# A change to a kernel

A Trainium2 kernel in raw Bass. Each change is traced through the code before it is run; then its result is given, and at the end why.

## The inputs

From the reference program:

~~~python
D_MODEL = 1024
BATCH = 1
SEQ = 1024
DEPTH = 1
N_META = 16
NORM_EPS = 1e-6
RWKV_HEADS = 16
RWKV_HEAD_DIM = 64
RWKV_WIDTH = RWKV_HEADS * RWKV_HEAD_DIM
DECAY_LORA = 64
AAA_LORA = 64
GATE_LORA = 128
RWKV_GN_EPS = 64e-5
RWKV_COLS = 3 * RWKV_WIDTH + DECAY_LORA + AAA_LORA + GATE_LORA
DIFF_HEADS = 8
DIFF_HEAD_DIM = 64
DIFF_V_DIM = 2 * DIFF_HEAD_DIM
DIFF_QK_WIDTH = DIFF_HEADS * 2 * DIFF_HEAD_DIM
DIFF_V_WIDTH = DIFF_HEADS * DIFF_V_DIM
DIFF_COLS = 2 * DIFF_QK_WIDTH + DIFF_V_WIDTH
ROPE_THETA = 500000.0
ROPE_DIM = DIFF_HEAD_DIM // 4
Q_BLOCK = 128
GATE_COLS = 2 * D_MODEL
IN_COLS = RWKV_COLS + DIFF_COLS + GATE_COLS
N_GROUPS = 4
EXPERTS_PER_GROUP = 8
N_EXPERTS = N_GROUPS * EXPERTS_PER_GROUP
TOP_K = 2
EXPERT_FF = 512
MOE_BLOCK = 128
kernel_name = 'hybrid_rwkv7_diffattn_hmoe'
~~~

The reference program's inputs, by name, type and shape:

~~~text
x: float32 [1, 1024, 1024]
meta_tokens: float32 [16, 1024]
norm1_w: float32 [1, 1024]
w_in: float32 [1, 1024, 8448]
rwkv_mu: float32 [1, 3328]
rwkv_w0: float32 [1, 1024]
rwkv_w2: float32 [1, 64, 1024]
rwkv_a0: float32 [1, 1024]
rwkv_a2: float32 [1, 64, 1024]
rwkv_g2: float32 [1, 128, 1024]
rwkv_k_k: float32 [1, 1024]
rwkv_k_a: float32 [1, 1024]
rwkv_r_k: float32 [1, 16, 64]
rwkv_ln_w: float32 [1, 1024]
rwkv_ln_b: float32 [1, 1024]
q_norm_w: float32 [1, 64]
k_norm_w: float32 [1, 64]
lambda_q1: float32 [1, 64]
lambda_k1: float32 [1, 64]
lambda_q2: float32 [1, 64]
lambda_k2: float32 [1, 64]
diff_subln_w: float32 [1, 128]
w_branch_rwkv: float32 [1, 1024, 1024]
w_branch_diff: float32 [1, 1024, 1024]
w_out: float32 [1, 1024, 1024]
norm2_w: float32 [1, 1024]
router_group_w: float32 [1, 1024, 4]
router_group_b: float32 [1, 4]
router_expert_w: float32 [1, 1024, 32]
router_expert_b: float32 [1, 32]
expert_w_gate: float32 [1, 32, 1024, 512]
expert_w_up: float32 [1, 32, 1024, 512]
expert_w_down: float32 [1, 32, 512, 1024]
~~~

## The kernel

This version passes the check below. Parts that the changes do not touch are left out, as marked.

~~~python
import math
from contextlib import ExitStack
import numpy as np
import concourse.bass as bass
from concourse import mybir
F32 = mybir.dt.float32
F32R = mybir.dt.float32r
I32 = mybir.dt.int32
BF16 = mybir.dt.bfloat16
U32 = mybir.dt.uint32
ALU = mybir.AluOpType
ACT = mybir.ActivationFunctionType
AX = mybir.AxisListType
META, SEQ, D = 16, 1024, 1024
T = META + SEQ
TT = 104
NT = T // TT
KD = D // 128
# ... lines 19 to 21 left out
RWKV_COLS = 3 * D + LW + LA + LG
RT = RWKV_COLS // 128
GT = 2 * D // 128
DH, DD = 8, 64
DIFF_COL = RWKV_COLS
GATE_COL = RWKV_COLS + 3 * D
ROPE, THETA = DD // 4, 500000.0
OPEN = 16
# ... lines 30 to 34 left out
    def __init__(self, eng, sem, start=0):
        self.eng, self.sem, self.n = eng, sem, start
    def __call__(self, ins):
        self.n += 1
        ins.then_inc(self.sem, 1)
        self.eng.wait_ge(self.sem, self.n + OPEN)
def scope(nc, st):
    def sb(name, shape, dt=F32):
        return st.enter_context(nc.sbuf_tensor(name, shape, dt))
    def ps(name, shape):
        return st.enter_context(nc.psum_tensor(name, shape, F32))
    sems = []
    def sem(name, first=OPEN):
# ... lines 48 to 57 stand in the diff
def constants(nc, c):
    with ExitStack() as st:
        sb, ps, sem, begin = scope(nc, st)
        zeroed = sem("ident_zeroed")
        block = begin()
        @block.gpsimd
        def _(pool):
            nc.gpsimd.memset(c.eps[:], EPS).then_inc(zeroed, 1)
            nc.gpsimd.memset(c.ident[:], 0.0).then_inc(zeroed, 1)
            pool.wait_ge(zeroed, 2 + OPEN)
            nc.gpsimd.affine_select(out=c.ident[:], in_=c.ident[:], compare_op=ALU.not_equal, fill=1.0,
                                    base=0, pattern=[[-1, 128]], channel_multiplier=1).then_inc(zeroed, 1)
            pool.wait_ge(zeroed, 3 + OPEN)
def norm1(nc, c):
    with ExitStack() as st:
        sb, ps, sem, begin = scope(nc, st)
        h = sb("n1_h", [TT, NT, D])
        sq = sb("n1_sq", [TT, D])
# ... lines 76 to 78 left out
        w = sb("n1_w", [TT, D])
        pt = ps("n1_pt", [128, 4, 2, 512])
        w_in = sem("n1_w_in")
        h_in = [sem(f"n1_h_in{t}") for t in range(NT)]
# ... lines 83 to 85 left out
        block = begin()
        here = lambda t: slice(t * TT, (t + 1) * TT)
        @block.gpsimd
        def _(pool):
            for x in (c.uH, c.uL):
                nc.gpsimd.memset(x[:, :, T:TP].bitcast(F32), 0.0).then_inc(padded, 1)
            pool.wait_ge(padded, 2 + OPEN)
# ... lines 93 to 95 left out
        def _(sp):
            sp.dma_start(h[0:META, 0, :], c.meta_tokens).then_inc(h_in[0], 16)
            sp.dma_start(h[META:TT, 0, :], c.x[0, 0:TT - META, :]).then_inc(h_in[0], 16)
            sp.dma_start(w[:], c.norm1_w.to_broadcast([TT, D])).then_inc(w_in, 16)
            for t in range(1, NT):
                sp.dma_start(h[:, t, :], c.x[0, t * TT - META:(t + 1) * TT - META, :]).then_inc(h_in[t], 16)
        @block.scalar
        def _(act):
            def spread(t):
                act.wait_ge(h_in[t], (32 if t == 0 else 16) + OPEN)
                nc.scalar.activation(sq[:], h[:, t, :], ACT.Square, accum_out=ms[:, t:t + 1]).then_inc(sq_done, 1)
                act.wait_ge(sq_done, t + 1 + OPEN)
                nc.scalar.activation(rs[:, t:t + 1], ms[:, t:t + 1], ACT.Sqrt, bias=c.eps[0:TT, :], scale=1.0 / D).then_inc(rs_done, 1)
            spread(0)
            spread(1)
            for t in range(NT):
                if t + 2 < NT:
                    spread(t + 2)
                act.wait_ge(t_done, t + 1 + OPEN)
                nc.scalar.copy(wide(c.uH, t), turned(t)).then_inc(high, 1)
        @block.vector
        def _(dve):
            def normed(t):
                dve.wait_ge(rs_done, t + 1 + OPEN)
                nc.vector.reciprocal(ri[:, t:t + 1], rs[:, t:t + 1]).then_inc(ri_done, 1)
                dve.wait_ge(ri_done, t + 1 + OPEN)
                nc.vector.scalar_tensor_tensor(out=h[:, t, :], in0=h[:, t, :], scalar=ri[:, t:t + 1], in1=w[:],
                                               op0=ALU.mult, op1=ALU.mult).then_inc(u_done, 1)
            dve.wait_ge(w_in, 16 + OPEN)
            normed(0)
            normed(1)
            for t in range(NT):
                if t + 2 < NT:
                    normed(t + 2)
                dve.wait_ge(high, t + 1 + OPEN)
                nc.vector.tensor_tensor(wide(c.uL, t), turned(t), wide(c.uH, t), ALU.subtract).then_inc(low, 1)
            dve.wait_ge(low, NT + OPEN)
        @block.tensor
        def _(pe):
            for t in range(NT):
                pe.wait_ge(u_done, t + 1 + OPEN)
                if t >= 4:
                    pe.wait_ge(low, t - 3 + OPEN)
                for k in range(KD):
                    last = nc.tensor.transpose(pt[:, t % 4, k // 4, (k % 4) * TT:(k % 4 + 1) * TT],
                                               h[:, t, k::KD], c.ident[0:TT, 0:TT])
                last.then_inc(t_done, 1)
# ... lines 143 to 147 left out
def project_recurrent(nc, c):
    with ExitStack() as st:
        sb, ps, sem, begin = scope(nc, st)
# ... lines 151 to 183 left out
        zero = sb("pf_zero", [SLOTS, D])
# ... lines 185 to 192 left out
        zeroed, cleared, head_in = sem("pf_zeroed"), sem("pf_cleared"), sem("pf_head_in")
# ... lines 194 to 202 left out
        block = begin()
        half = lambda h: slice(64 * h, 64 * h + 64)
# ... lines 205 to 223 left out
        def _(pool):
            tt = nc.gpsimd.tensor_tensor
            nc.gpsimd.memset(zero[:], 0.0).then_inc(zeroed, 1)
            for p in range(NF):
                pool.wait_ge(prep_act, ac(p, "Pi"))
                pool.wait_ge(prep_dve, dv(p, "kp"))
                tt(kh[:], kp[:], Pi[:], ALU.mult).then_inc(prep_pool, 1)
                pool.wait_ge(prep_dve, dv(p, "kk"))
                pool.wait_ge(wide_read["wa"], 6 * p + 6 + OPEN)
                if p > 0:
                    pool.wait_ge(stored[BHAT], 16 * p + OPEN)
                tt(b_[:], kk[:], a[:, p % 2, :], ALU.mult).then_inc(prep_pool, 1)
                pool.wait_ge(prep_pool, po(p, "b"))
                tt(b_[:], b_[:], Pi[:], ALU.mult).then_inc(prep_pool, 1)
        @block.sync
        def _(sp):
# ... lines 240 to 264 left out
            for j, src in enumerate((mu[:, 0:D], mu[:, D:2 * D], mu[:, 2 * D:3 * D], c.rwkv_w0, c.rwkv_a0,
# ... lines 266 to 268 left out
            sp.dma_start(rows_[NF * NP:NF * NP + 2, :], row(mu[:, 3 * D:RWKV_COLS])).then_inc(consts, 16)
            load_lora(0)
            load_lora(1)
            for n in range(2, NTILE + 1):
                if n == 8:
                    sp.wait_ge(zeroed, 1 + OPEN)
                    for x in range(NE, NBLK):
                        sp.dma_start(c.yD[x * SLOTS:(x + 1) * SLOTS, :], zero[:]).then_inc(cleared, 16)
# ... lines 277 to 290 left out
            sp.wait_ge(cleared, 16 * OVER + OPEN)
# ... lines 292 to 295 left out
        def _(pe):
            def wide_piece(kind, p, j):
# ... lines 298 to 314 left out
                elif kind == "wa":
# ... lines 316 to 324 left out
                    for h in range(2):
                        last = mm(wide[:, h, 0:hi - lo_], wa[half(h), p % 2, :], lo[half(h), 0, lo_:hi], start=True, stop=True)
# ... lines 327 to 337 left out
            def multiply(n):
# ... lines 339 to 343 left out
                for k in range(KD):
                    for j, (ww, uu) in enumerate(((wH, c.uH), (wH, c.uL), (wL, c.uH))):
# ... lines 346 to 367 left out
        def _(act):
# ... lines 369 to 377 left out
            def decay_and_rate(p):
                for j, (lo_, hi) in enumerate(PIECES):
# ... lines 380 to 407 left out
            def gate(p):
                for j, (lo_, hi) in enumerate(PIECES):
# ... lines 410 to 422 left out
            for n in range(NTILE):
# ... lines 424 to 438 left out
                elif j == 1:
                    roots(p, (2,))
                    gate(p)
# ... lines 442 to 444 left out
        def _(dve):
# ... lines 446 to 510 left out
            for h in range(2):
                nc.vector.memset(ones[half(h), half(h)], 1.0).then_inc(made, 1)
# ... lines 513 to 549 left out
def project_heads(nc, c):
    NB = 2 * D // 512
    G = 512 // DD
    with ExitStack() as st:
        sb, ps, sem, begin = scope(nc, st)
# ... lines 555 to 589 left out
        block = begin()
        w_v = c.w_in.rearrange("o (p k) f -> p (o k) f", k=KD)
        U = 2 * NT
# ... lines 593 to 595 left out
        def _(sp):
            for j, src in enumerate((c.q_norm_w, c.k_norm_w)):
                sp.dma_start(nw[:, j, :], src.to_broadcast([TT, DD])).then_inc(tables, 16)
            sp.dma_start(cos[:], c.rope_cos).then_inc(tables, 16)
            sp.dma_start(sin[:], c.rope_sin).then_inc(tables, 16)
            with sp.Fori(0, NB + 1) as i:
                sp.wait_ge(low, KD * i + KD + OPEN)
                sp.dma_start(w[:], w_v[:, :, bass.ds(i * 512 + DIFF_COL + 512, 512)]).then_inc(w_ready, 16)
        def multiply(pe, b, t, slot, blk=None):
            for k in range(KD):
                if blk is not None:
                    pe.wait_ge(low, KD * blk + k + 1 + OPEN)
                for j, (uu, ww) in enumerate(((c.uH, wH), (c.uH, wL), (c.uL, wH))):
# ... lines 609 to 619 left out
        def _(pe):
            def turn(i, u):
                pe.wait_ge(roped, U * i + u + 1 + OPEN)
                pe.wait_ge(staged, U * i + u - 1 + OPEN) if u >= 2 else pe.wait_ge(staged, U * i + OPEN)
                for k in range(4):
                    last = nc.tensor.transpose(tp[:, u % 2, k * TT:(k + 1) * TT],
                                               qn[:, u % 2, k * 128:(k + 1) * 128], c.ident[0:TT, 0:TT])
                last.then_inc(turned, 1)
            with pe.Fori(0, NI) as i:
                for u in range(U):
                    b, t = divmod(u, NT)
                    pe.wait_ge(normed, U * i + u - 1 + OPEN) if u >= 2 else pe.wait_ge(normed, U * i + OPEN)
                    multiply(pe, b, t, u % 2, 2 * i + b if t == 0 else None)
                    if u >= 1:
                        turn(i, u - 1)
                turn(i, U - 1)
            pe.wait_ge(normed, QK + OPEN)
            for u in range(U):
                b, t = divmod(u, NT)
                if u >= 2:
                    pe.wait_ge(v_copied, u - 1 + OPEN)
                multiply(pe, b, t, u % 2, 2 * NI + b if t == 0 else None)
        @block.scalar
        def _(act):
            def stage(i, u):
# ... lines 645 to 650 left out
                if t == NT - 1:
                    act.wait_ge(staged, U * i + u + 1 + OPEN)
                    act.dma_start(c.qkT[bass.ds(8 * i + 4 * b, 4)].rearrange("k p t -> p k t"),
# ... lines 654 to 656 left out
            with act.Fori(0, NI) as i:
# ... lines 658 to 685 left out
        def _(dve):
# ... lines 687 to 691 left out
            for part in range(2):
                with dve.Fori(part * (NI // 2), (part + 1) * (NI // 2)) as i:
# ... lines 694 to 716 left out
        def _(pool):
            pool.wait_ge(tables, 64 + OPEN)
            with pool.Fori(0, NI) as i:
                ch = Chain(pool, rope_step, 3 * U * i)
                for u in range(U):
                    b, t = divmod(u, NT)
                    pool.wait_ge(normed, U * i + u + 1 + OPEN)
                    q3 = qn[:, u % 2, :].rearrange("p (g d) -> p g d", g=G)
                    h = ROPE // 2
                    cs = cos[:, t, :].unsqueeze(1).to_broadcast([TT, G, ROPE])
                    sn = sin[:, t, :].unsqueeze(1).to_broadcast([TT, G, ROPE])
                    ch(nc.gpsimd.tensor_tensor(ra[:], q3[:, :, 0:ROPE], cs, ALU.mult))
                    ch(nc.gpsimd.tensor_tensor(rb[:, :, 0:h], q3[:, :, h:ROPE], sn[:, :, 0:h], ALU.mult))
                    ch(nc.gpsimd.tensor_tensor(rb[:, :, h:ROPE], q3[:, :, 0:h], sn[:, :, h:ROPE], ALU.mult))
                    nc.gpsimd.tensor_tensor(q3[:, :, 0:ROPE], ra[:], rb[:], ALU.add).then_inc(roped, 1)
                    pool.wait_ge(roped, U * i + u + 1 + OPEN)
def attention(nc, c):
    with ExitStack() as st:
        sb, ps, sem, begin = scope(nc, st)
# ... lines 736 to 780 left out
        block = begin()
        NU = DH * NS
        NG2 = 2 * GT
# ... lines 784 to 800 left out
        def _(sp):
            def load_w(g):
                if g >= 2:
                    sp.wait_ge(gw_low, g - 1 + OPEN)
                sp.dma_start(w[:, g % 2], c.w_in.rearrange("o (p k) f -> p (o k) f", k=KD)[:, :, GATE_COL + g * 128:GATE_COL + (g + 1) * 128]).then_inc(gw_in[g % 2], 16)
# ... lines 806 to 817 left out
            def store_gate(x):
                sp.wait_ge(g_copied, x + 1 + OPEN)
                sp.dma_start(c.pT[RT + x // 2, :, META + x % 2 * 512:META + (x % 2 + 1) * 512], gev[:, x % 2, :]).then_inc(g_stored[x % 2], 16)
            load_w(0)
            load(0)
            load_w(1)
            for j, src in enumerate((c.lambda_q1, c.lambda_k1, c.lambda_q2, c.lambda_k2)):
                sp.dma_start(lams[:, j, :], src.to_broadcast([TS, DD])).then_inc(tables, 16)
            load(1)
# ... lines 827 to 836 stand in the diff
                sp.wait_ge(stored[s], 16 * NU // 2 + OPEN)
                sp.wait_ge(g_stored[s], 16 * GT + OPEN)
        @block.gpsimd
        def _(pool):
            nc.gpsimd.memset(maskf[:], 0.0).then_inc(mask_made, 1)
            pool.wait_ge(mask_made, 1 + OPEN)
            nc.gpsimd.affine_select(out=maskf[:], in_=maskf[:], compare_op=ALU.is_ge, fill=-3.0e38,
                                    base=0, pattern=[[-1, TS]], channel_multiplier=1).then_inc(mask_made, 1)
        @block.tensor
        def _(pe):
            filled = [0]
            def fill(n):
                for m in range(filled[0], min(filled[0] + n, NG2 * FIRST)):
                    x, step = divmod(m, FIRST)
                    kk, j = divmod(step, 3)
                    g, half = divmod(x, 2)
                    if step == 0:
                        pe.wait_ge(g_copied, x + OPEN)
                        if half == 0:
                            pe.wait_ge(gw_low, g + 1 + OPEN)
                    ww, uu = ((wH, c.uH), (wH, c.uL), (wL, c.uH))[j]
                    last = nc.tensor.matmul(bank[:, GATE:GATE + 512], ww[:, g % 2, kk, :],
                                            uu[:, kk, META + half * 512:META + (half + 1) * 512],
# ... lines 860 to 863 left out
            def score(u, n, p):
                lo, hi = p
                s, t = u // NS % 2, u % NS
                half = slice(64 * n, 64 * n + 64)
                at = place(u, n)
                return nc.tensor.matmul(bank[:, at + lo:at + hi], q[half, s, META + t * TS:META + (t + 1) * TS],
                                        k[half, s, lo:hi], start=True, stop=hi <= keys(u) - TS)
            def masked(u, n):
                first, at = keys(u) - TS, place(u, n)
                for lo, hi in pieces(u, n):
                    if hi > first:
                        cut = max(lo, first)
                        last = nc.tensor.matmul(bank[:, at + cut:at + hi], identb[:], mask[:, cut - first:hi - first],
# ... lines 877 to 891 left out
            def turn(u, g):
                if g == 0:
                    pe.wait_ge(mixed, u + 1 + OPEN)
                for x, j in enumerate(groups(u)[g]):
# ... lines 896 to 898 left out
            def times(u, g):
# ... lines 900 to 903 left out
                for x, j in enumerate(groups(u)[g]):
# ... lines 905 to 930 left out
        def _(dve):
# ... lines 932 to 976 left out
            for u in range(NU + 1):
# ... lines 978 to 986 left out
                if u % 4 == 2 and u // 4 + 2 < GT:
                    gate_split(u // 4 + 2)
        @block.scalar
        def _(act):
# ... lines 991 to 1016 left out
            for u in range(NU + 1):
# ... lines 1018 to 1025 left out
                if u % 4 == 2 and u // 4 + 2 < GT:
# ... lines 1027 to 1029 left out
def rwkv(nc, c):
    with ExitStack() as st:
        sb, ps, sem, begin = scope(nc, st)
# ... lines 1033 to 1074 left out
        block = begin()
        mm, tr = nc.tensor.matmul, nc.tensor.transpose
        half = lambda h: slice(64 * h, 64 * h + 64)
# ... lines 1078 to 1085 left out
        GN_MID = {"sum0": "dve", "sum1": "dve", "mean": "dve", "sub": "pool", "sq": "pool", "var0": "dve", "var1": "dve",
                  "std": "act", "rin": "dve", "nrm": "pool", "t0": "pe", "e0": "act", "t1": "pe", "e1": "act", "t2": "pe",
                  "e2": "act", "add": "pool", "gate": "pool"}
        GN_END = dict(GN_MID, sub="dve", sq="act", nrm="dve", add="dve", gate="dve")
# ... lines 1090 to 1094 left out
        def round_(r):
# ... lines 1096 to 1101 left out
            for k, n in enumerate((2, 6, 7, 8, 9, 10, 11, 12, 13)):
# ... lines 1103 to 1115 left out
        SPREAD = {"sum0": 0, "sum1": 1, "mean": 1, "sub": 1, "sq": 1, "var0": 6, "var1": 7, "std": 8, "rin": 9, "nrm": 9,
                  "t0": 13, "e0": 13, "t1": 14, "e1": 14, "t2": 15, "e2": 15, "add": 15, "gate": 15}
# ... lines 1118 to 1138 left out
        def _(sp):
# ... lines 1140 to 1145 left out
            def load_rest(p):
                z = p % 2
                if p >= 2:
                    sp.wait_ge(*gn_at(p - 2, "gate"))
                for dst, j in ((bon, BONUS), (g, GATED)):
                    sp.dma_start(dst[:, z], c.rwD[p, j]).then_inc(e_in[z], 16)
            def store(p):
                sp.wait_ge(*gn_at(p, "gate"))
# ... lines 1154 to 1168 left out
        def _(pe):
            def masked(ch):
# ... lines 1171 to 1175 left out
                for j in range(2):
                    for h in range(2):
                        last = mm(bank[0:TT, h, 2 * j * TT:(2 * j + 2) * TT].rearrange("p (a t) -> p a t", a=2),
                                  bk[half(h), z, j, cols], kr[half(h), z, :, cols], start=True, stop=True)
                last.then_inc(m_done, 1)
            def solve(ch, n):
# ... lines 1182 to 1185 left out
                if n == 2:
                    if ch >= 2:
                        pe.wait_ge(*at_dve(ch - 2, 13))
                    for h in range(2):
                        last = mm(bank[0:TT, bx + h, 0:TT], kr[half(h), z, 0, cols], bk[half(h), z, 0, cols], start=True, stop=True)
# ... lines 1191 to 1244 left out
            def seq(ch, q):
                p, z, cols = place(ch)
                t, m, s = ch % NT, ch % MS, ch % TS4
                vv = lambda h: tok[:, s, 2, half(h)]
# ... lines 1249 to 1259 left out
                elif q == 2:
                    pe.wait_ge(seq_act, 4 * ch + 1 + OPEN)
                    for h in range(2):
                        last = mm(o(1, h), Qf[:, s, h, :], R[:, half(h)], start=True, stop=True)
                elif q == 3:
                    pe.wait_ge(*at_dve(ch, 13))
                    pe.wait_ge(seq_act, 4 * ch + 2 + OPEN)
                    for h in range(2):
                        last = mm(o(0, h), Gf[:, s, h, :], R2[:, half(h)], start=True, stop=True)
# ... lines 1269 to 1274 left out
                else:
                    if t < NT - 1:
                        pe.wait_ge(seq_add, added(ch))
                    for h in range(2):
                        mm(o(2, h), M4[:, m, h, 1, :], Uu[:, half(h)], start=(t == 0 or h == 0), stop=False, skip_group_check=t > 0)
# ... lines 1280 to 1377 left out
        def _(pool):
            def solve(ch, n):
                ln = ch % 2
                eye = c.ident[0:TT, 0:TT].unsqueeze(1).to_broadcast([TT, 2, TT])
                if n == 6:
                    pool.wait_ge(m_read, ch + 1 + OPEN)
                    if ch >= 2:
                        pool.wait_ge(*at_dve(ch - 2, 9))
                    nc.gpsimd.tensor_tensor(Q[:, ln, 0], M4[:, ch % MS, :, 0, :], eye, ALU.add).then_inc(spool[ln], 1)
            def norm(p, name):
                if who(p)[name] == "pool":
                    norm_wide(nc.gpsimd, p, name).then_inc(gn["pool"], 1)
            walk({"solve": solve, "gn": norm})
        @block.vector
        def _(dve):
# ... lines 1393 to 1465 left out
            for h in range(2):
                nc.vector.memset(ones[half(h), half(h)], 1.0).then_inc(made, 1)
# ... lines 1468 to 1472 left out
NE = NG * EG
FF = 512
SLOTS = 128
OVER = 2 * SEQ // (SLOTS + 1)
NBLK = NE + OVER
BIG = 1.0e30
TS = 128
NS = SEQ // TS
def three(nc, out, aH, aL, bH, bL, first, last):
    nc.tensor.matmul(out, aH, bH, start=first, stop=False)
    nc.tensor.matmul(out, aL, bH, start=False, stop=False)
    return nc.tensor.matmul(out, aH, bL, start=False, stop=last)
def merge_branches(nc, c):
    with ExitStack() as st:
        sb, ps, sem, begin = scope(nc, st)
# ... lines 1488 to 1490 left out
        stage = sb("mb_stage", [128, 2, D])
# ... lines 1492 to 1502 left out
        y_in = [sem(f"mb_y_in{k}") for k in range(KD)]
# ... lines 1504 to 1509 left out
        w_high, w_low = sem("mb_w_high"), sem("mb_w_low")
        o_squared, ms_done, rs_done, ri_done = (sem("mb_" + n) for n in ("o_squared", "ms_done", "rs_done", "ri_done"))
        o_normed, o_turned, o_high, o_low = (sem("mb_o_" + n) for n in ("normed", "turned", "high", "low"))
        product, opened, gated, summed = sem("mb_product"), sem("mb_opened"), sem("mb_gated"), sem("mb_summed")
        block = begin()
# ... lines 1515 to 1517 left out
        def _(sp):
            def load_w(q):
                src = (c.w_branch_rwkv, c.w_branch_diff)[q // KD]
                if q >= 2:
                    sp.wait_ge(w_low, q - 1 + OPEN)
                i = q % KD
                sp.dma_start(w[:, q % 2], src.rearrange("o (k p) f -> p (o k) f", p=128)[:, :, i * 128:(i + 1) * 128]).then_inc(w_in[q % 2], 16)
# ... lines 1525 to 1537 left out
            load_w(0)
            for k in range(KD):
                sp.dma_start(c.mT[:, k, :], c.yrT[k, :, META:]).then_inc(y_in[k], 16)
            load_w(1)
# ... lines 1542 to 1546 left out
            for q in range(NU):
# ... lines 1548 to 1552 left out
                if q + 2 < NU:
                    load_w(q + 2)
                    load_g(q + 2)
        @block.tensor
        def _(pe):
            def unit(q):
                aH, aL = (yH, yL) if q < KD else (oH, oL)
                pe.wait_ge(w_low, q + 1 + OPEN)
# ... lines 1561 to 1590 left out
        def _(act):
# ... lines 1592 to 1616 left out
            for k in range(KD):
                act.wait_ge(y_in[k], 16 + OPEN)
# ... lines 1619 to 1639 left out
        def _(dve):
            tt = nc.vector.tensor_tensor
            def w_split(q):
                dve.wait_ge(w_high, q + 1 + OPEN)
                tt(wL[:, q % 2], w[:, q % 2], wH[:, q % 2], ALU.subtract).then_inc(w_low, 1)
# ... lines 1645 to 1664 left out
            def gate(q):
# ... lines 1666 to 1673 left out
                else:
                    if q > KD:
                        dve.wait_ge(summed, i + OPEN)
                    tt(split(part[:]), src, g, ALU.mult).then_inc(gated, 1)
                    dve.wait_ge(gated, q + 1 + OPEN)
                    tt(c.mT[:, i, :], c.mT[:, i, :], part[:], ALU.add).then_inc(summed, 1)
# ... lines 1680 to 1690 left out
            for q in range(NU):
# ... lines 1692 to 1697 left out
                gate(q)
# ... lines 1699 to 1702 left out
def output_and_route(nc, c):
    NR = NG + NE
    with ExitStack() as st:
        sb, ps, sem, begin = scope(nc, st)
# ... lines 1707 to 1710 left out
        n2 = sb("or_n2", [TS, D])
        h = sb("or_h", [TS, 2, D])
        sq = sb("or_sq", [TS, D])
# ... lines 1714 to 1716 left out
        u = sb("or_u", [TS, 2, D])
# ... lines 1718 to 1720 left out
        h_in = [sem(f"or_h_in{s}") for s in range(2)]
# ... lines 1722 to 1734 left out
        block = begin()
        @block.sync
        def _(sp):
            for s in range(2):
                sp.dma_start(h[:, s, :], c.x[0, s * TS:(s + 1) * TS, :]).then_inc(h_in[s], 16)
            sp.dma_start(n2[:], c.norm2_w.to_broadcast([TS, D])).then_inc(w_in, 16)
            sp.dma_start(wr[:, :, 0:NG], c.router_group_w.rearrange("o (k p) e -> p (o k) e", p=128)).then_inc(w_in, 16)
            sp.dma_start(wr[:, :, NG:NR], c.router_expert_w.rearrange("o (k p) e -> p (o k) e", p=128)).then_inc(w_in, 16)
            for t in range(NS):
                s, m = t % 2, t // 2
                if t >= 2:
                    sp.wait_ge(normed, t - 1 + OPEN)
                    sp.wait_ge(h_out[s], 16 * m + OPEN)
                    sp.dma_start(h[:, s, :], c.x[0, t * TS:(t + 1) * TS, :]).then_inc(h_in[s], 16)
                sp.wait_ge(added, t + 1 + OPEN)
                sp.dma_start(c.h2D[t], h[:, s, :]).then_inc(h_out[s], 16)
                sp.wait_ge(normed, t + 1 + OPEN)
                sp.dma_start(c.u2D[t * TS:(t + 1) * TS, :], u[:, s, :]).then_inc(u_out[s], 16)
            for s in range(2):
                sp.wait_ge(h_out[s], 16 * NS // 2 + OPEN)
                sp.wait_ge(u_out[s], 16 * NS // 2 + OPEN)
# ... lines 1756 to 1794 left out
        def _(dve):
# ... lines 1796 to 1802 left out
            for t in range(NS):
                s = t % 2
                dve.wait_ge(product, t + 1 + OPEN)
                dve.wait_ge(h_in[s], 16 * (t // 2 + 1) + OPEN)
# ... lines 1807 to 1818 left out
        def _(act):
# ... lines 1820 to 1832 left out
            for t in range(NS):
# ... lines 1834 to 1839 left out
                nc.scalar.activation(rs[:, s:s + 1], ms[:, s:s + 1], ACT.Sqrt, bias=c.eps[:],
                                     scale=1.0 / D).then_inc(rs_done, 1)
# ... lines 1842 to 1848 left out
def dispatch(nc, c):
    with ExitStack() as st:
        sb, ps, sem, begin = scope(nc, st)
# ... lines 1852 to 1863 left out
        ob = sb("di_ob", [128, OVER, NE])
        obi = sb("di_obi", [128, 1, OVER])
        of = sb("di_of", [128, 2, OVER])
# ... lines 1867 to 1881 left out
        cleared = sem("di_cleared", 0)
        scattered = [sem(f"di_scattered{j}", 0) for j in range(2)]
        block = begin()
        @block.sync
        def _(sp):
            sp.dma_start(bias[:, 0:NG], c.router_group_b.to_broadcast([TS, NG])).then_inc(b_in, 16)
            sp.dma_start(bias[:, NG:], c.router_expert_b.to_broadcast([TS, NE])).then_inc(b_in, 16)
            for s in range(2):
                for dst, src in zip((c.wgu[:, s, 0], c.wgu[:, s, 1], c.wd[:, s]), expert_weights(c, s)):
                    sp.dma_start(dst, src).then_inc(first_in, 16)
            sp.wait_ge(first_in, 96 + OPEN)
        @block.gpsimd
        def _(pool):
# ... lines 1895 to 1898 left out
            nc.gpsimd.iota(obi[:], pattern=[[0, 1], [1, OVER]], base=0, channel_multiplier=0,
# ... lines 1900 to 1911 left out
            for t in range(NS):
                for j in range(2):
                    if t >= 1:
                        pool.wait_ge(scattered[j], 16 * t)
                    pool.indirect_dma_start(c.slotD, bass.IndirectOffsetOnAxis(ap=c.sidx[:, j, t:t + 1], axis=0),
# ... lines 1917 to 1920 left out
        def _(act):
            act.wait_ge(shifted, 1 + OPEN)
            nc.scalar.activation(ge[:], ge[:], ACT.Exp).then_inc(g_exp, 1)
            act.wait_ge(shifted, 2 + OPEN)
            nc.scalar.activation(sm[:, E2, :], sm[:, DF, :], ACT.Exp).then_inc(e2_exp, 1)
        @block.tensor
        def _(pe):
            pe.wait_ge(o_ready, 1 + OPEN)
            pe.wait_ge(made, 9 + OPEN)
            flat = lambda x: x.rearrange("p t e -> p (t e)")
            nc.tensor.matmul(pR[:, 0:NS * NE], lt[:], flat(O[:]), start=True, stop=False)
            nc.tensor.matmul(pR[:, 0:NS * NE], ones[:, 0:TS], flat(pre[:]), start=False, stop=True)
            nc.tensor.matmul(pC[:, 0:NE], ones[:], O[:, NS - 1, :], start=True, stop=False)
            nc.tensor.matmul(pC[:, 0:NE], ones[:], pre[:, NS - 1, :], start=False, stop=True).then_inc(ranked, 1)
        @block.vector
        def _(dve):
# ... lines 1937 to 1944 left out
            def first_max(vals, n, m, idx, oh, over):
                ch(red(r(m), vals, AX.X, ALU.max))
                ch(tt(oh, vals, over(r(m)), ALU.is_lt))
                ch(nc.vector.scalar_tensor_tensor(out=oh, in0=oh, scalar=1000.0, in1=iot(n), op0=ALU.mult, op1=ALU.add))
                ch(red(r(idx), oh, AX.X, ALU.min))
                ch(tt(oh, iot(n), over(r(idx)), ALU.is_equal))
# ... lines 1951 to 1965 left out
            dve.sem_inc(o_ready, 1)
# ... lines 1967 to 1971 left out
            ch(nc.vector.reciprocal(c.gate[:, 0, :], r(DEN)))
            ch(tt(c.gate[:, 1, :], c.gate[:, 0, :], r(E2), ALU.mult))
# ... lines 1974 to 1990 left out
            for j, oh in enumerate((oh1, oh2)):
                ch(tt(t2[:], slot[:], oh[:], ALU.mult))
                ch(red(sf[:, j, :], t2[:], AX.X, ALU.add))
                nc.vector.tensor_copy(c.sidx[:, j, :], sf[:, j, :]).then_inc(slots_done, 1)
            ch(tt(ob[:], nov[:, INC, :].unsqueeze(1).to_broadcast([128, OVER, NE]),
                  obi[:, 0, :].unsqueeze(2).to_broadcast([128, OVER, NE]), ALU.is_le))
# ... lines 1997 to 1999 left out
            ch(nc.vector.tensor_copy(c.over[:], of[0:1, :, :]))
def expert_weights(c, e):
    return [w.rearrange("o e (p k) f -> (o e) p k f", k=k)[bass.ds(e, 1)].rearrange("o p k f -> (o p) k f")
            for w, k in ((c.expert_w_gate, KD), (c.expert_w_up, KD), (c.expert_w_down, FF // 128))]
def experts(nc, c):
    with ExitStack() as st:
        sb, ps, sem, begin = scope(nc, st)
        wgu, wd = c.wgu, c.wd
        idx = sb("ex_idx", [SLOTS, 2], U32)
        x = sb("ex_x", [SLOTS, 2, D])
        xTH = sb("ex_xTH", [128, 2, KD, SLOTS], F32R)
        xTL = sb("ex_xTL", [128, 2, KD, SLOTS], F32R)
        sg = sb("ex_sg", [SLOTS, FF])
        hid = sb("ex_hid", [SLOTS, FF])
        hTH = sb("ex_hTH", [128, FF // 128, SLOTS], F32R)
        hTL = sb("ex_hTL", [128, FF // 128, SLOTS], F32R)
        y = sb("ex_y", [SLOTS, 2, D])
        wH = sb("ex_wH", [128, 2, KD * FF], F32R)
        wL = sb("ex_wL", [128, 2, KD * FF], F32R)
        bank = ps("ex_bank", [128, 8, 512])
        idx_in = [sem(f"ex_idx_in{s}", 0) for s in range(2)]
# ... lines 2021 to 2027 stand in the diff
        y_moved = sem("ex_y_moved")
        y_out = [sem(f"ex_y_out{s}") for s in range(2)]
        block = begin()
        FK = FF // 128
        HALF = KD * FF // 2
        GATE_BANK = (2, 7)
        UP_BANK = 3
        G, U, DN = range(3)
        rank = lambda j, n: 3 * n + (-1, 1, 3)[j]
        ORANK = 3 * NE
        def raw(j, s):
            return (wgu[:, s, j].rearrange("p k f -> p (k f)") if j < 2 else wd[:, s].rearrange("p k f -> p (k f)"))
        def load(sp, j, s, e):
            dst = wgu[:, s, j] if j < 2 else wd[:, s]
            sp.dma_start(dst, expert_weights(c, e)[j]).then_inc(w_in[j][s], 16)
        @block.sync
        def _(sp):
            def reload(j, s, n, r):
                sp.wait_ge(w_low, 2 * r + 2 + OPEN)
                load(sp, j, s, n + 2)
            reload(G, 0, 0, 0)
            with sp.Fori(0, NE // 2 - 2) as i:
                for s in range(2):
                    n = 2 * i + s
                    reload(U, s, n, rank(U, n))
                    reload(G, 1 - s, n + 1, rank(G, n + 1))
                    reload(DN, s, n, rank(DN, n))
            n = NE - 4
            reload(U, 0, n, rank(U, n))
            reload(G, 1, n + 1, rank(G, n + 1))
# ... lines 2058 to 2073 stand in the diff
                pool.dma_start(idx[:, s:s + 1], c.slotD[bass.ds(n * SLOTS, SLOTS), :].bitcast(U32)).then_inc(idx_in[s], 16)
                pool.wait_ge(idx_in[s], 16 * times + 16)
                pool.sem_inc(asked, 1)
                pool.indirect_dma_start(x[:, s, :], None, c.u2D, bass.IndirectOffsetOnAxis(ap=idx[:, s:s + 1], axis=0)).then_inc(gathered[s], 16)
            with pool.Fori(0, NE // 2) as i:
                for s in range(2):
# ... lines 2080 to 2090 stand in the diff
            return nc.tensor.matmul(out, aH, bL, start=False, stop=last)
        def turn_x(pe, s, n, times):
            pe.wait_ge(gathered[s], 16 * times + 16)
            pe.wait_ge(x_low, n + OPEN)
            for k in range(KD):
                last = nc.tensor.transpose(bank[:, k // 4, (k % 4) * 128:(k % 4 + 1) * 128], x[:, s, k::KD], c.ident[:])
            last.then_inc(x_turned, 1)
        def into_hidden(pe, out, s, r, w):
            for h in range(2):
                pe.wait_ge(w_low, 2 * r + h + 1 + OPEN)
# ... lines 2101 to 2104 left out
        def gate(pe, s, n, r, w):
# ... lines 2106 to 2116 left out
        def project(pe, n, r, w):
            pe.wait_ge(h_low, n + 1 + OPEN)
            pe.wait_ge(y_moved, n + OPEN)
            for h in range(2):
                pe.wait_ge(w_low, 2 * r + h + 1 + OPEN)
                for k in range(2 * h, 2 * h + 2):
                    for o in range(2):
                        cols = slice(k * D + o * 512, k * D + (o + 1) * 512)
# ... lines 2125 to 2128 left out
        def _(pe):
            turn_x(pe, 0, 0, 0)
            turn_x(pe, 1, 1, 0)
            gate(pe, 0, 0, 0, 0)
            up(pe, 0, 0, rank(U, 0), 1)
            with pe.Fori(0, NE // 2 - 1) as i:
                for s in range(2):
                    n = 2 * i + s
                    gate(pe, 1 - s, n + 1, rank(G, n + 1), s)
                    turn_h(pe, n)
                    turn_x(pe, s, n + 2, i + 1)
                    project(pe, n, rank(DN, n), 1 - s)
                    up(pe, 1 - s, n + 1, rank(U, n + 1), s)
            n = NE - 2
            gate(pe, 1, n + 1, rank(G, n + 1), 0)
            turn_h(pe, n)
            project(pe, n, rank(DN, n), 1)
            up(pe, 1, n + 1, rank(U, n + 1), 0)
# ... lines 2147 to 2154 stand in the diff
                    gate(pe, 0, n + NE, r, 0)
# ... lines 2156 to 2161 stand in the diff
                act.wait_ge(w_in[j][s], 16 * times + OPEN)
                act.wait_ge(w_used, free + OPEN)
                part = slice(h * HALF, (h + 1) * HALF)
                nc.scalar.copy(wH[:, w, part], raw(j, s)[:, part]).then_inc(w_high, 1)
            def split(j, s, h, r, w, times):
                high(j, s, h, r, w, times, 2 * (r - 2) + h + 1)
            def move_x(s, n):
                act.wait_ge(x_turned, n + 1 + OPEN)
                nc.scalar.copy(xTH[:, s].rearrange("p (b k) t -> p b (k t)", b=2), bank[:, 0:2, :]).then_inc(x_high, 1)
            def open_gate(s, n, r):
# ... lines 2172 to 2177 left out
            def move_y(s, n, times, r):
# ... lines 2179 to 2182 left out
                act.dma_start(c.yD[bass.ds(n * SLOTS, SLOTS), :], y[:, s, :]).then_inc(y_out[s], 16)
# ... lines 2184 to 2194 left out
            with act.Fori(0, NE // 2 - 1) as i:
# ... lines 2196 to 2205 left out
                    for h in range(2):
                        split(DN, 1 - s, h, rank(DN, n + 1), s, i + s)
            n, i = NE - 2, NE // 2 - 1
            split(U, 1, 0, rank(U, n + 1), 0, i)
            move_h(n)
            split(U, 1, 1, rank(U, n + 1), 0, i)
            open_gate(1, n + 1, rank(G, n + 1))
            move_y(0, n, i, rank(DN, n))
            for h in range(2):
                split(DN, 1, h, ORANK - 1, 1, i)
# ... lines 2216 to 2223 stand in the diff
                    for h in range(2):
                        high(G, 0, h, r, 0, n + NE // 2, 2 * r)
                    for h in range(2):
                        high(U, 0, h, r + 1, 1, n + NE // 2, 2 * r)
                    for h in range(2):
                        high(DN, 0, h, r + 2, 0, n + NE // 2, 2 * r + 2)
                    open_gate(0, n + NE, r)
                    move_h(n + NE)
# ... lines 2232 to 2237 stand in the diff
        def _(dve):
            def low(j, s, h, r, w):
                dve.wait_ge(w_high, 2 * r + h + 1 + OPEN)
                part = slice(h * HALF, (h + 1) * HALF)
                nc.vector.tensor_tensor(wL[:, w, part], raw(j, s)[:, part], wH[:, w, part], ALU.subtract).then_inc(w_low, 1)
            def low_x(s, n):
                dve.wait_ge(x_high, n + 1 + OPEN)
                flat = lambda t: t[:, s].rearrange("p (b k) t -> p b (k t)", b=2)
                nc.vector.tensor_tensor(flat(xTL), bank[:, 0:2, :], flat(xTH), ALU.subtract).then_inc(x_low, 1)
            def low_h(n):
# ... lines 2248 to 2268 left out
            with dve.Fori(0, NE // 2 - 1) as i:
# ... lines 2270 to 2276 left out
                        low(G, s, h, rank(G, n + 2), 1 - s)
                    low(DN, 1 - s, 0, rank(DN, n + 1), s)
                    mix(1 - s, n + 1, rank(U, n + 1))
                    low(DN, 1 - s, 1, rank(DN, n + 1), s)
            n = NE - 2
            low_h(n)
            for h in range(2):
                low(U, 1, h, rank(U, n + 1), 0)
            low(DN, 1, 0, ORANK - 1, 1)
            mix(1, n + 1, rank(U, n + 1))
# ... lines 2287 to 2294 stand in the diff
                    for j in range(3):
                        for h in range(2):
# ... lines 2297 to 2346 stand in the diff
    c.meta_tokens = ins["meta_tokens"]
    c.norm1_w = ins["norm1_w"]
    c.w_in = ins["w_in"]
    c.rwkv_mu = ins["rwkv_mu"]
    c.rwkv_w0 = ins["rwkv_w0"]
    c.rwkv_w2 = ins["rwkv_w2"]
    c.rwkv_a0 = ins["rwkv_a0"]
    c.rwkv_a2 = ins["rwkv_a2"]
    c.rwkv_g2 = ins["rwkv_g2"]
# ... lines 2356 to 2385 left out
    c.vD = dram("s_v", [NT, TT, D])
    c.yrT = dram("s_yrT", [KD, 128, T])
    c.h2D = dram("s_h2", [NS, TS, D])
    c.u2D = dram("s_u2", [SEQ, D])
    c.slotD = dram("s_slot", [NBLK * SLOTS, 1], I32)
    c.yD = dram("s_y", [NBLK * SLOTS, D])
    c.oD = dram("s_o", [NS, TS, D])
    c.pT = dram("s_pT", [RT + GT, 128, T])
    c.rwD = dram("s_rw", [NF, 7, 128, T])
    with ExitStack() as st:
        sb = lambda name, shape, dt=F32: st.enter_context(nc.sbuf_tensor(name, shape, dt))
# ... lines 2397 to 2399 left out
        c.gate = sb("gate", [TS, 2, NS])
        c.sidx = sb("sidx", [TS, 2, NS], U32)
        c.over = sb("over", [1, 2, OVER], I32)
# ... lines 2403 to 2405 left out
        with ExitStack() as st2:
# ... lines 2407 to 2413 left out
            if upto >= 3 and not skip_at:
                attention(nc, c)
        if upto >= 4:
            rwkv(nc, c)
        if upto >= 5:
            with ExitStack() as st2:
                c.mT = st2.enter_context(nc.sbuf_tensor("mT", [128, KD, SEQ], F32))
                c.wideH = st2.enter_context(nc.sbuf_tensor("wideH", [128, KD, SEQ], F32R))
                c.wideL = st2.enter_context(nc.sbuf_tensor("wideL", [128, KD, SEQ], F32R))
                merge_branches(nc, c)
                if upto >= 6:
                    output_and_route(nc, c)
            with ExitStack() as st2:
                c.wgu = st2.enter_context(nc.sbuf_tensor("wgu", [128, 2, 2, KD, FF], F32))
                c.wd = st2.enter_context(nc.sbuf_tensor("wd", [128, 2, FF // 128, D], F32))
                if upto >= 7:
# ... lines 2430 to 2437 stand in the diff
    ang = np.arange(T, dtype=np.float32)[:, None] * freq[None, :].astype(np.float32)
    cos, sin = np.cos(ang), np.sin(ang)
    tiles = lambda a: np.ascontiguousarray(a.reshape(NT, TT, ROPE).transpose(1, 0, 2).astype(np.float32))
    return tiles(np.concatenate([cos, cos], 1)), tiles(np.concatenate([-sin, sin], 1))
def chunk_masks():
    p, f = np.arange(TT)[:, None], np.arange(TT)[None, :]
    same = p // SUB == f // SUB
    mask4 = np.stack([-1.0 * (same & (p < f)), 1.0 * (p <= f), 1.0 * (p < f), 1.0 * (p <= f)], 1)
    maskn = np.stack([-1.0 * (same & (p > f)), -1.0 * (~same & (p > f))], 1)
    return mask4.astype(np.float32), maskn.astype(np.float32)
_CONST = dict(zip(("rope_cos", "rope_sin", "mask4", "maskn"), rope_tables() + chunk_masks()))
def kernel(**inputs):
# ... lines 2450 to 2461 left out
    out = nc.dram_tensor("out_0", [1, SEQ, D], F32, kind="ExternalOutput").ap()
# ... lines 2463 to 2465 left out
~~~

## The check

Each version is built for the chip and then run in the instruction-level simulator with its race detector on. The run must end, and the outputs must be finite and agree with the reference within bounds. A version can fail by a data race, a semaphore race, a deadlock, NaN or inf, wrong values, a read of memory that it has not written, or a refusal by the build. The simulator fills memory that was never written with NaN and refuses most reads of bytes that still belong to an earlier tile.

## Change 1, to the kernel above

~~~diff
--- before.py
+++ after.py
@@ -48,10 +48,10 @@
         sems.append((nc.alloc_semaphore(name), first))
         return sems[-1][0]
     def begin():
-        for x, first in sems:
-            if first:
-                nc.gpsimd.sem_inc(x, first)
         nc.all_engine_barrier()
+        opening = [(x, first) for x, first in sems if first]
+        for n, (x, first) in enumerate(opening):
+            (nc.gpsimd, nc.tensor, nc.vector, nc.scalar)[n % 4].sem_inc(x, first)
         return st.enter_context(nc.Block())
     st.callback(lambda: nc.clear_and_free_semaphores([x for x, _ in sems]))
     return sb, ps, sem, begin
@@ -827,10 +827,10 @@
             for u in range(NU + 1):
                 if u % 2 == 0 and u // 2 < NG2:
                     store_gate(u // 2)
+                if u % 4 == 0 and u // 4 + 2 < GT:
+                    load_w(u // 4 + 2)
                 if u >= 1:
                     store(u - 1)
-                if u % 4 == 2 and u // 4 + 2 < GT:
-                    load_w(u // 4 + 2)
                 if u % NS == 1 and 1 < u // NS + 1 < DH:
                     load(u // NS + 1)
             for s in range(2):
@@ -2021,7 +2021,7 @@
         gathered = [sem(f"ex_gathered{s}", 0) for s in range(2)]
         w_in = [[sem(f"ex_w{j}_in{s}") for s in range(2)] for j in "gud"]
         w_high, w_low, w_used = sem("ex_w_high"), sem("ex_w_low"), sem("ex_w_used")
-        asked, over_stored = sem("ex_asked"), sem("ex_over_stored")
+        asked, over_stored, rows_in = sem("ex_asked"), sem("ex_over_stored"), sem("ex_rows_in")
         x_turned, x_high, x_low = sem("ex_x_turned"), sem("ex_x_high"), sem("ex_x_low")
         opened, silu, mixed = sem("ex_opened"), sem("ex_silu"), sem("ex_mixed")
         h_turned, h_high, h_low = sem("ex_h_turned"), sem("ex_h_high"), sem("ex_h_low")
@@ -2058,16 +2058,24 @@
             reload(DN, 0, n, rank(DN, n))
             reload(U, 1, n + 1, rank(U, n + 1))
             reload(DN, 1, n + 1, rank(DN, n + 1))
+            sp.wait_ge(w_low, 2 * rank(U, NE - 1) + 2 + OPEN)
+            sp.dma_start(wgu[:, 1].rearrange("p a k f -> p (a k f)").rearrange("p (n d) -> p n d", d=D),
+                         c.h2D.rearrange("n p d -> p n d")).then_inc(rows_in, 16)
+            sp.wait_ge(rows_in, 16 + OPEN)
             expert = sp.alloc_register("ex_sp_expert")
             used = sp.alloc_register("ex_sp_used")
-            with sp.Fori(0, OVER) as n:
-                sp.reg_load(used, c.over[0:1, 1, bass.ds(n, 1)])
+            def overflow(n):
+                if n == OVER:
+                    return
+                sp.reg_load(used, c.over[0:1, 1, n:n + 1])
                 with sp.If_ne(used, 0):
-                    sp.reg_load(expert, c.over[0:1, 0, bass.ds(n, 1)])
+                    sp.reg_load(expert, c.over[0:1, 0, n:n + 1])
                     sp.wait_ge(w_low, 2 * (ORANK + 3 * n) + OPEN)
                     e = sp.snap(expert, min_val=0, max_val=NE - 1)
                     for j in range(3):
                         load(sp, j, 0, e)
+                    overflow(n + 1)
+            overflow(0)
         @block.gpsimd
         def _(pool):
             def gather(s, n, times):
@@ -2080,11 +2088,15 @@
                     pool.wait_ge(x_turned, 2 * i + OPEN)
                     gather(s, 2 * i + s, i)
             used = pool.alloc_register("ex_pool_used")
-            with pool.Fori(0, OVER) as n:
-                pool.reg_load(used, c.over[0:1, 1, bass.ds(n, 1)])
+            def overflow(n):
+                if n == OVER:
+                    return
+                pool.reg_load(used, c.over[0:1, 1, n:n + 1])
                 with pool.If_ne(used, 0):
                     pool.wait_ge(x_turned, n + NE + OPEN)
                     gather(0, n + NE, n + NE // 2)
+                    overflow(n + 1)
+            overflow(0)
         def three(out, aH, aL, bH, bL, first, last):
             nc.tensor.matmul(out, aH, bH, start=first, stop=False)
             nc.tensor.matmul(out, aL, bH, start=False, stop=False)
@@ -2147,8 +2159,10 @@
             turn_h(pe, n + 1)
             project(pe, n + 1, ORANK - 1, 1)
             used = pe.alloc_register("ex_pe_used")
-            with pe.Fori(0, OVER) as n:
-                pe.reg_load(used, c.over[0:1, 1, bass.ds(n, 1)])
+            def overflow(n):
+                if n == OVER:
+                    return
+                pe.reg_load(used, c.over[0:1, 1, n:n + 1])
                 with pe.If_ne(used, 0):
                     r = ORANK + 3 * n
                     turn_x(pe, 0, n + NE, n + NE // 2)
@@ -2156,6 +2170,8 @@
                     up(pe, 0, n + NE, r + 1, 1)
                     turn_h(pe, n + NE)
                     project(pe, n + NE, r + 2, 0)
+                    overflow(n + 1)
+            overflow(0)
         @block.scalar
         def _(act):
             def high(j, s, h, r, w, times, free):
@@ -2216,8 +2232,10 @@
             move_h(n + 1)
             move_y(1, n + 1, i, ORANK - 1)
             used = act.alloc_register("ex_act_used")
-            with act.Fori(0, OVER) as n:
-                act.reg_load(used, c.over[0:1, 1, bass.ds(n, 1)])
+            def overflow(n):
+                if n == OVER:
+                    return
+                act.reg_load(used, c.over[0:1, 1, n:n + 1])
                 with act.If_ne(used, 0):
                     r = ORANK + 3 * n
                     move_x(0, n + NE)
@@ -2232,6 +2250,8 @@
                     move_y(0, n + NE, n + NE // 2, r + 2)
                     act.wait_ge(y_out[0], 16 * (n + NE // 2 + 1) + OPEN)
                     act.sem_inc(over_stored, 1)
+                    overflow(n + 1)
+            overflow(0)
             for s in range(2):
                 act.wait_ge(y_out[s], 16 * NE // 2 + OPEN)
         @block.vector
@@ -2287,8 +2307,10 @@
             low(DN, 1, 1, ORANK - 1, 1)
             low_h(n + 1)
             used = dve.alloc_register("ex_dve_used")
-            with dve.Fori(0, OVER) as n:
-                dve.reg_load(used, c.over[0:1, 1, bass.ds(n, 1)])
+            def overflow(n):
+                if n == OVER:
+                    return
+                dve.reg_load(used, c.over[0:1, 1, n:n + 1])
                 with dve.If_ne(used, 0):
                     r = ORANK + 3 * n
                     low_x(0, n + NE)
@@ -2297,50 +2319,39 @@
                             low(j, 0, h, r + j, j % 2)
                     mix(0, n + NE, r + 1)
                     low_h(n + NE)
+                    overflow(n + 1)
+            overflow(0)
 def combine(nc, c):
     with ExitStack() as st:
         sb, ps, sem, begin = scope(nc, st)
-        h = sb("co_h", [TS, 2, D])
-        y = sb("co_y", [TS, 2, 2, D])
-        h_in = [sem(f"co_h_in{s}") for s in range(2)]
-        y_in = [[sem(f"co_y_in{s}{j}", 0) for j in range(2)] for s in range(2)]
+        h = c.wgu[:, 1].rearrange("p a k f -> p (a k f)").rearrange("p (n d) -> p n d", d=D)
+        y = sb("co_y", [TS, NS, 2, D])
+        y_in = [sem(f"co_y_in{t}", 0) for t in range(NS)]
         half = sem("co_half")
         summed = sem("co_summed")
-        out = [sem(f"co_out{s}") for s in range(2)]
+        out = sem("co_out")
         block = begin()
+        @block.gpsimd
+        def _(pool):
+            for t in range(NS):
+                for j in range(2):
+                    pool.indirect_dma_start(y[:, t, j, :], None, c.yD,
+                                            bass.IndirectOffsetOnAxis(ap=c.sidx[:, j, t:t + 1], axis=0)).then_inc(y_in[t], 16)
+        @block.vector
+        def _(dve):
+            for t in range(NS):
+                dve.wait_ge(y_in[t], 32)
+                nc.vector.scalar_tensor_tensor(out=h[:, t, :], in0=y[:, t, 0, :], scalar=c.gate[:, 0, t:t + 1], in1=h[:, t, :],
+                                               op0=ALU.mult, op1=ALU.add).then_inc(half, 1)
+                dve.wait_ge(half, t + 1 + OPEN)
+                nc.vector.scalar_tensor_tensor(out=h[:, t, :], in0=y[:, t, 1, :], scalar=c.gate[:, 1, t:t + 1], in1=h[:, t, :],
+                                               op0=ALU.mult, op1=ALU.add).then_inc(summed, 1)
         @block.sync
         def _(sp):
             for t in range(NS):
-                if t >= 2:
-                    sp.wait_ge(out[t % 2], 16 * (t // 2) + OPEN)
-                sp.dma_start(h[:, t % 2, :], c.h2D[t]).then_inc(h_in[t % 2], 16)
-        @block.gpsimd
-        def _(pool):
-            for t in range(NS):
-                if t >= 2:
-                    pool.wait_ge(summed, t - 1 + OPEN)
-                for j in range(2):
-                    pool.indirect_dma_start(y[:, t % 2, j, :], None, c.yD,
-                                            bass.IndirectOffsetOnAxis(ap=c.sidx[:, j, t:t + 1], axis=0)).then_inc(y_in[t % 2][j], 16)
-        @block.vector
-        def _(dve):
-            for t in range(NS):
-                s = t % 2
-                dve.wait_ge(h_in[s], 16 * (t // 2) + 16 + OPEN)
-                dve.wait_ge(y_in[s][0], 16 * (t // 2) + 16)
-                nc.vector.scalar_tensor_tensor(out=h[:, s, :], in0=y[:, s, 0, :], scalar=c.gate[:, 0, t:t + 1], in1=h[:, s, :],
-                                               op0=ALU.mult, op1=ALU.add).then_inc(half, 1)
-                dve.wait_ge(half, t + 1 + OPEN)
-                dve.wait_ge(y_in[s][1], 16 * (t // 2) + 16)
-                nc.vector.scalar_tensor_tensor(out=h[:, s, :], in0=y[:, s, 1, :], scalar=c.gate[:, 1, t:t + 1], in1=h[:, s, :],
-                                               op0=ALU.mult, op1=ALU.add).then_inc(summed, 1)
-        @block.scalar
-        def _(act):
-            for t in range(NS):
-                act.wait_ge(summed, t + 1 + OPEN)
-                act.dma_start(c.out[0, t * TS:(t + 1) * TS, :], h[:, t % 2, :]).then_inc(out[t % 2], 16)
-            for s in range(2):
-                act.wait_ge(out[s], 16 * NS // 2 + OPEN)
+                sp.wait_ge(summed, t + 1 + OPEN)
+                sp.dma_start(c.out[0, t * TS:(t + 1) * TS, :], h[:, t, :]).then_inc(out, 16)
+            sp.wait_ge(out, 16 * NS + OPEN)
 def build(nc, ins, out, cst, upto=99, skip_at=False):
     c = Shared()
     c.x = ins["x"]
@@ -2430,8 +2441,8 @@
                     dispatch(nc, c)
                 if upto >= 8:
                     experts(nc, c)
-            if upto >= 9:
-                combine(nc, c)
+                if upto >= 9:
+                    combine(nc, c)
 def rope_tables():
     half = ROPE // 2
     freq = np.exp(np.float32(-math.log(THETA)) * np.arange(half, dtype=np.float32) * np.float32(2.0) / np.float32(ROPE))
~~~

### Trace

1. The hunks, in order.
 - `begin`: the barrier now precedes the opening increments, which are dealt to gpsimd, tensor, vector and scalar in turn.
 - `attention`, sync: `load_w` moves from u%4==2 (after `store`) to u%4==0 (before `store`); touches `w`, `gw_in`, `gw_low`.
 - `experts`: new semaphore `rows_in`.
 - `experts`, sync: DMA of `c.h2D` into `wgu[:, 1]`; the overflow loop becomes nested `If_ne` with Python n.
 - `experts`, gpsimd, tensor, scalar, vector: the same nesting.
 - `combine`: `h` is a view of `wgu[:, 1]`; `y` is [128, 8, 2, 1024]; `y_in[t]`, `half`, `summed`, `out`; blocks rewritten.
 - Build: `combine` moves inside the scope that owns `wgu`.

2. `begin`, clears. A scope's semaphores are cleared by the callback at its exit. The next scope reaches `nc.all_engine_barrier()` before any increment, and opening increments now come from four engines. Can an opening be wiped by a late clear? The clear is emitted before the barrier and the openings after it, so the barrier stands between them for every engine. That closes.

3. `begin`, waits. Nothing now orders an opening before the body of another engine. Can a wait pass without its opening? A wait such as `dve.wait_ge(high, t + 1 + OPEN)` asks for 17 to 26; `high` receives 10 ones in all, so the opening 16 is required. `w_in` in `norm1` asks for 32 and receives one DMA of 16: both are required. `h_in[0]` asks for 48 from two DMAs plus the opening: all are required. `tables` in `project_heads` asks for 80 from four DMAs plus the opening. `cleared` asks for 16*15+16, again the total.

4. Waits with many later increments need a bound on run-ahead. For `gw_in[0]`, 32 without the opening would take the DMA of `load_w(2)`, which waits for `gw_low` at 17, that is, for split 0, whose input is the first DMA. For `act.wait_ge(w_in[j][s], 16 * times + OPEN)` with times 0, the threshold 16 could come from a DMA instead of the opening; but that DMA follows `sp.wait_ge(w_low, 2 * r + 2 + OPEN)`, which follows this very copy through `w_high`. For `wide_read["wa"]`, 22 at p = 0 without the opening takes more than three p's of six; `a[:, p % 2, :]` holds two, but the act waits on it are among omitted lines. A consumer or producer that is also the opener issues the opening first in its own stream. In the printed lines no wait is met by a substitute.

5. Can a missing opening hang anything? Each opening stands ahead of its engine's block with no wait before it, after a barrier that all reach. `sem_inc` is used on dve, pool and act in passing code; tensor is the same kind of sequencer semaphore operation, which the Trainium skill counts as sequencer-only. Nothing blocks.

6. `attention`. At u = 4m, `store_gate(2m)` comes first, then `load_w(m+2)` waits `gw_low` at m+1+16, then `store(u-1)`.
 - u = 0: `load_w(2)` waits for split 0, fed by `load_w(0)` before the loop.
 - u = 4: `load_w(3)` waits for split 1, fed by `load_w(1)`.
 - u = 8: `load_w(4)` waits for split 2, which dve traces at u = 2 from the load issued at sync's u = 0.
 - Last: g = 15 at u = 52, waiting for split 13, traced at u = 46.
 Is there a cycle through `store`? Split m stands at 4m-6 in dve, earlier than any store now behind the load, and its load was queued eight trips before. Slot m%2 has been read by the split that raises `gw_low`. No cycle, no overwrite.

7. `sp.wait_ge(w_low, 2 * rank(U, NE - 1) + 2 + OPEN)`: rank(U, 31) = 94, so 190 + 16. Ranks run G31 = 92, DN30 = 93, U31 = 94, then DN31 at `ORANK - 1` = 95. `w_low` counts two per rank, so 190 means that both halves of U31 and everything earlier are subtracted. `wgu[:, 1]` holds G and U of odd experts; each subtraction waits for the scalar copy through `w_high`, so both readers are done. The tensor engine reads `wH` and `wL`. Later ranks in slot 1 use `wd`, and the overflow loads go to slot 0. No reader or writer of `wgu[:, 1]` remains.

8. The new DMA: 2*8*512 = 8192 floats per partition = 8*1024, dim 0 is the 128 partitions, and each later step stays within a row. Source `h2D` as p n d has 4 KiB runs, far from the 65,535 descriptor limit. `h2D` was written in `output_and_route`, whose sync waits `h_out` in full. `rows_in` reaches 32 by opening plus DMA, and sync waits for it before its block ends.

9. Nested overflow. Does a later used block after an unused one get skipped? `ob` compares the inclusive count `INC` with iota, which numbers overflow blocks consecutively, so the used flags should form a prefix; the flag's own lines are left out. All five engines read the same `c.over` and take the same depth. Counts are unchanged: `2 * (ORANK + 3 * n)` at n = 0 is 192, at n = 14 it is 276. The view `c.over[0:1, 1, n:n + 1]` stays at n ≤ 14. `bass.ds` with plain integers already occurs in `expert_weights(c, s)` and in `move_y(0, n, ...)` for n = 30. Fifteen `snap` values of one register, nested, could press on register allocation; each is taken after its own `reg_load`, so values are fresh, but the allocator's limit is not printed.

10. `combine`, inputs. `h[:, t, :]` is written by the `rows_in` DMA, completed before the end of `experts`, then the barrier in `begin`. `yD` stores are waited through `y_out` by act, overflow included. The scope stays open, so `wgu` is not reallocated. Space: `wgu` 64 KiB, `wd` 32 KiB, `y` 64 KiB, total 160 KiB plus small persistent tensors, under 208 KiB.

11. `combine`, trips. t = 0: two gathers raise `y_in[0]` to 32 from 0; the wait for 32 needs both, so sharing one semaphore is exact. Every t has its own slot of `y`, so dropping the pool's `summed` wait leaves no overwrite. dve then `half` 17, second sum, `summed` 17, sync stores row 0. t = 7: `half` 24, `summed` 24. `out` ends at 144 = 16*8 + 16, the whole total. The skill warns that in-flight DMAs sharing a semaphore blur partial counts; only the total is awaited here. Sixteen gathers outstanding are 128 rows each, about 9 descriptors per engine apiece, small beside a 16 KiB ring.

12. Weighing. The riskiest new access is the DMA into `wgu[:, 1]`; the wait for 206 on `w_low` closes it. The residual doubts are the unordered openings as a race detector sees them, and registers in fifteen nested blocks. The forecast is that the version passes.

Verdict before the run: it passes the check (chance of passing: 75 in 100).

### Result

The version passed the check. It also gave the right result on a Trainium2 chip.

## Why change 1 passed

A near version failed with a semaphore race:

~~~text
SemaphoreRace: SP (I-378) increments semaphore 101:pf_w_ready1 from 0 to 16 but is not ordered after Pool (I-376), which cleared it: on hardware the increment may land before that and be discarded.
~~~

From that version to this one:

~~~diff
--- before.py
+++ after.py
@@ -49,9 +49,8 @@
         return sems[-1][0]
     def begin():
-        engines = (nc.gpsimd, nc.sync, nc.scalar, nc.vector, nc.tensor)
-        for n, (x, first) in enumerate(sems):
-            if first:
-                engines[n % 5].sem_inc(x, first)
         nc.all_engine_barrier()
+        opening = [(x, first) for x, first in sems if first]
+        for n, (x, first) in enumerate(opening):
+            (nc.gpsimd, nc.tensor, nc.vector, nc.scalar)[n % 4].sem_inc(x, first)
         return st.enter_context(nc.Block())
     st.callback(lambda: nc.clear_and_free_semaphores([x for x, _ in sems]))
~~~

The place most easily broken is `begin`. In the kernel before change 1 every opening came from `nc.gpsimd`, and the near version's message names Pool as the engine that clears. Program order on that one engine therefore kept a clear ahead of the next increment of the same semaphore.

The change deals openings to four engines. What keeps this right is `nc.all_engine_barrier()`, now placed before `(nc.gpsimd, nc.tensor, nc.vector, nc.scalar)[n % 4].sem_inc(x, first)`. The callback's clear at scope exit lies before the barrier, and every opening after it.

The near version also spread the openings, with `engines[n % 5].sem_inc(x, first)`, but ahead of the barrier. There SP (I-378) raised `pf_w_ready1` from 0 to 16, which is likely its opening, unordered after Pool's clear (I-376). That clear likely belongs to the preceding scope's use of semaphore 101, freed and allocated again. On hardware the opening might be discarded, and a wait counting `OPEN` could then stay short; not run. Moving the barrier removes that pair. Dropping `nc.sync` alone would leave other engines unordered.

The deciding rule comes from the message: an increment must be ordered after the clear of its semaphore.

The trace in hindsight. The forecast was right. Step 2 decided it: clear before the barrier, openings after it, the very order that the near version lacked. Recounted: `OVER` 15, split 13 at u = 46, 206 on `w_low`, 192 to 276, 160 KiB and 144 on `out` all hold. Step 12 put the `wgu[:, 1]` DMA first among the risks, while the near failure lay in `begin`; it kept the openings as a residual doubt. Step 3's "Nothing now orders an opening before the body" guesses at what `nc.Block()` emits. Step 4 on `a[:, p % 2, :]` and step 9 on the used flags rest on left-out lines. The result settles the openings under the race detector and the registers of the nested blocks; the chip run also gave the right result.

To carry over. When semaphore openings move from the engine that clears to several engines, check that a barrier stands between the previous scope's clear and each first increment of a reused semaphore, and that waits still count the opening.
